# A change to a kernel

A Trainium2 kernel in raw Bass. Each change is traced through the code before it is run; then its result is given, and at the end why.

## The inputs

From the reference program:

~~~python
D_MODEL = 2048
BATCH = 1
SEQ = 256
DEPTH = 1
DEC_BATCH = 8
DEC_SEQ = 8
PAST_LEN = 1024
PAGE_SIZE = 128
N_HEADS = 16
HEAD_DIM = 64
KV_HEADS = 4
NSA_WIDTH = N_HEADS * HEAD_DIM
KV_WIDTH = KV_HEADS * HEAD_DIM
ROT_DIM = HEAD_DIM // 4
ROPE_THETA = 500000.0
L_CMP = 32
STRIDE = 16
CMP_R = L_CMP // STRIDE
CMP_HIDDEN = 128
L_SEL = 64
SEL_RATIO = L_SEL // STRIDE
SEL_INNER = (L_SEL - L_CMP) // STRIDE + 1
TOP_N = 16
WINDOW = 512
WIN_QB = 128
SEL_QB = 32
SGU_WIDTH = D_MODEL // 2
SGU_GROUPS = 8
SGU_GROUP_DIM = SGU_WIDTH // SGU_GROUPS
CHUNK = 128
MIX_WIDTH = NSA_WIDTH + SGU_WIDTH
IN_COLS = NSA_WIDTH + 6 * KV_WIDTH + 3 * N_HEADS + 2 * SGU_WIDTH
N_MEM = 256
MEM_HEADS = 4
MEM_HEAD_DIM = 128
MEM_WIDTH = MEM_HEADS * MEM_HEAD_DIM
N_GROUPS = 4
EXPERTS_PER_GROUP = 4
N_EXPERTS = N_GROUPS * EXPERTS_PER_GROUP
TOP_K_IN_GROUP = 2
EXPERT_FF = 512
EPS = 1e-6
NEG_INF = -1e30
BIG = 1e9
kernel_name = 'nsa_gmlp_hybrid_step'
~~~

The reference program's inputs, by name, type and shape:

~~~text
x_prompt: float32 [1, 256, 2048]
x_sample: float32 [8, 8, 2048]
cache_cmp_k: float32 [1, 80, 128, 4, 64]
cache_cmp_v: float32 [1, 80, 128, 4, 64]
cache_sel_k: float32 [1, 80, 128, 4, 64]
cache_sel_v: float32 [1, 80, 128, 4, 64]
cache_win_k: float32 [1, 8, 512, 4, 64]
cache_win_v: float32 [1, 8, 512, 4, 64]
cache_mem_k: float32 [1, 8, 256, 4, 128]
cache_mem_v: float32 [1, 8, 256, 4, 128]
page_table: int32 [8, 8]
mem_prompt: float32 [1, 256, 2048]
w_in: float32 [1, 2048, 4656]
g_attn_norm: float32 [1, 2048]
pe_cmp_k: float32 [1, 32, 64]
w_cmp_k1: float32 [1, 2048, 128]
w_cmp_k2: float32 [1, 128, 64]
pe_cmp_v: float32 [1, 32, 64]
w_cmp_v1: float32 [1, 2048, 128]
w_cmp_v2: float32 [1, 128, 64]
g_sgu_v: float32 [1, 1024]
w_sgu: float32 [1, 8, 128, 128]
b_sgu: float32 [1, 8, 128]
g_nsa_out: float32 [1, 1024]
g_sgu_out: float32 [1, 1024]
w_out: float32 [1, 2048, 2048]
g_mem_norm: float32 [1, 2048]
g_mem_src: float32 [1, 2048]
w_mem_q: float32 [1, 2048, 512]
w_mem_k: float32 [1, 2048, 512]
w_mem_v: float32 [1, 2048, 512]
w_mem_o: float32 [1, 512, 2048]
g_moe_norm: float32 [1, 2048]
w_router_group: float32 [1, 2048, 4]
w_router_expert: float32 [1, 2048, 16]
w_exp_gate: float32 [1, 16, 2048, 512]
w_exp_up: float32 [1, 16, 2048, 512]
w_exp_down: float32 [1, 16, 512, 2048]
g_final: float32 [2048]
~~~

## The kernel

This version passes the check below. Parts that the changes do not touch are left out, as marked.

~~~python
from contextlib import ExitStack, contextmanager
import concourse.bass as bass
import numpy as np
from concourse import mybir
F32 = mybir.dt.float32
I32 = mybir.dt.int32
ALU = mybir.AluOpType
ACT = mybir.ActivationFunctionType
AX = mybir.AxisListType.X
D = 2048
P = 128
KC = D // P
SEQ = 256
NB = 8
NT = 8
NS = NB * NT
PAST = 1024
PAGE = 128
NPG = PAST // PAGE
NH = 16
HD = 64
NG = 4
NJ = NH // NG
KVW = NG * HD
ROT = 16
STRIDE = 16
CH = 128
NSUB = PAST // STRIDE
NCS = NSUB - 1
NSUBP = SEQ // STRIDE
NCP = NSUBP - 1
STRIDE_ROWS = PAGE // STRIDE
LSEL = 64
NBLK = PAST // LSEL
WIN = 512
# ... lines 36 to 41 stand in the diff
MW = MH * MD
NE = 16
FF = 512
EPS = 1e-6
NEG = -1e30
HUGE = 3e38
SCALE = HD ** -0.5
MSCALE = MD ** -0.5
Q_COLS = 1024
Z_COLS = IN_COLS - Q_COLS
C_KC, C_VC, C_KS, C_VS, C_KW, C_VW, C_G, C_U, C_V = 0, 256, 512, 768, 1024, 1280, 1536, 1584, 2608
TILES = 3
TOK = SEQ + NS
TURNS_MAX = NE + 2 * (SEQ + NS) // NS
BLANK = 1 << 20
def shape_constants():
    p = np.arange(P)
    rows = np.zeros((TILES, P))
    rows[0], rows[1] = p, P + p
    rows[2] = PAST + p % NT
# ... lines 62 to 69 left out
    parts = {
# ... lines 71 to 89 left out
        "first": np.tile(4.0 - np.arange(4), (P, 1)),
        "tile_over": np.tile(np.array([-1.0, NS, 2 * NS, 3 * NS, 4 * NS]), (P, 1)),
        "before": np.tile((np.arange(NE)[None, :] < np.arange(NE)[:, None]).reshape(1, -1) * 1.0, (P, 1)),
# ... lines 93 to 110 left out
        self.sem, self.n, self.turn, self.eng = sem, 0, 0, None
# ... lines 112 to 114 left out
    def link(self, ins):
        self.n += 1
        ins.then_inc(self.sem, 1)
        self.eng.wait_ge(self.sem, self.turn + self.n)
# ... lines 119 to 124 left out
def trunk(nc, A, out, scratch, const_at):
    top = ExitStack()
    with top:
        def sb(scope, name, shape, dt=F32):
            return scope.enter_context(nc.sbuf_tensor(name, shape, dt))
        kept_sems, phase_sems = [], []
        def sem(name, keep=False):
            handle = nc.alloc_semaphore(name=name)
            (kept_sems if keep else phase_sems).append(handle)
            return handle
# ... lines 135 to 138 left out
        bank2 = [top.enter_context(nc.psum_tensor(f"bank2_{i}", [P, 1024], F32)) for i in range(4)]
        bank = [bank2[i // 2][:, 512 * (i % 2):512 * (i % 2) + 512] for i in range(8)]
# ... lines 141 to 143 left out
        const = sb(top, "const", [P, n_const])
        def cst(name, **dims):
            a, n = const_at[name]
# ... lines 147 to 152 stand in the diff
        gain_moe = sb(top, "gain_moe", [P, KC])
        gain_mix = sb(top, "gain_mix", [P, KC])
        mem_scope = top.enter_context(ExitStack())
        mem_kT = mem_scope.enter_context(nc.sbuf_tensor("mem_kT", [P, MH, NMEM], F32, side="right"))
        mem_kv = mem_scope.enter_context(nc.sbuf_tensor("mem_kv", [P, 2, 2 * MW], F32, side="right"))
        window_out = sem("window_out", True)
        w_view = lambda name: A[name][0].rearrange("(p c) n -> p c n", c=KC)
# ... lines 160 to 166 stand in the diff
            pool.indirect_dma_start(out=raw[:, u, :], out_offset=None,
                                    in_=A[("cache_cmp_k", "cache_cmp_v")[u]][0].rearrange("p (n s) g d -> (p n) (s g d)", s=STRIDE),
                                    in_offset=bass.IndirectOffsetOnAxis(ap=cmp_rows[:, i:i + 1], axis=0)).then_inc(raw_loaded[u], 16)
# ... lines 170 to 190 stand in the diff
            x_loaded = [sem(f"x_loaded{r}") for r in range(TILES)]
            wk_loaded = [sem(f"wk_loaded{q}") for q in range(4)]
            first_loaded, gain_loaded, wv_loaded, const_loaded, pages_in, pages_cast, pages_spread = (sem(x) for x in (
                "first_loaded", "gain_loaded", "wv_loaded", "const_loaded", "pages_in", "pages_cast", "pages_spread"))
            squared, scaled, rooted, normed, turned, drained, mem_made, mem_kept = (sem("start_" + x) for x in (
                "squared", "scaled", "rooted", "normed", "turned", "drained", "mem_made", "mem_kept"))
            NORMS = [(mem_x[:, r, :], P, mem_loaded[r], gain_src, hmT[:, :, r * P:(r + 1) * P], hn[:, r, :]) for r in range(2)] \
# ... lines 198 to 200 left out
            with nc.Block() as block:
                @block.sync
                def _(sp):
                    sp.dma_start(mem_x[:, 0, :], A["mem_prompt"][0, 0:P]).then_inc(mem_loaded[0], 16)
                    sp.dma_start(const[:, 0:P], A["const"][:, 0:P]).then_inc(first_loaded, 16)
                    sp.dma_start(gain_src[:, :], A["g_mem_src"][0].rearrange("(p c) -> p c", c=KC)).then_inc(first_loaded, 16)
                    sp.dma_start(mem_x[:, 1, :], A["mem_prompt"][0, P:2 * P]).then_inc(mem_loaded[1], 16)
                    for q in range(4):
                        sp.dma_start(wbuf[0][:, 4 * q:4 * q + 4, :], w_view("w_mem_k")[:, 4 * q:4 * q + 4, :]).then_inc(wk_loaded[q], 16)
                    for r in range(2):
                        sp.dma_start(x0[:, r, :], A["x_prompt"][0, r * P:(r + 1) * P, :]).then_inc(x_loaded[r], 16)
# ... lines 212 to 225 stand in the diff
                    for k, (src, rows, loaded, _, _, to) in enumerate(NORMS):
                        act.wait_ge(loaded, 16)
                        if k >= 3:
                            act.wait_ge(turned, 4 * (k - 2))
                        act.activation(to, src, ACT.Square, accum_out=ms[0:rows, k:k + 1]).then_inc(squared, 1)
                        act.wait_ge(scaled, k + 1)
                        act.activation(ms[0:rows, k:k + 1], ms[0:rows, k:k + 1], ACT.Sqrt).then_inc(rooted, 1)
# ... lines 233 to 236 left out
                def _(dve):
                    own = dve_steps.on(dve)
                    def normalise(k):
                        src, rows, _, _, _, to = NORMS[k]
# ... lines 241 to 246 left out
                    def drain(k):
                        _, rows, _, gain, dst, _ = NORMS[k]
# ... lines 249 to 267 left out
                def _(pe):
                    def turn(k):
                        _, rows, _, _, _, of = NORMS[k]
# ... lines 271 to 298 left out
                    pe.wait_ge(const_loaded, 16 * 5)
                    pe.wait_ge(pages_cast, 1)
                    pe.matmul(bank[7][:, 0:NB // 2], cst("page_of")[0:2 * NPG, :], pages_f[:, :], start=True, stop=True).then_inc(pages_spread, 1)
        Z = sb(attn, "Z", [P, TILES, Z_COLS])
        qT = sb(attn, "qT", [P, 8, TOK])
        qrT = sb(attn, "qrT", [P, 8, TOK])
        kT = sb(attn, "kT", [P, 4, TOK])
# ... lines 306 to 326 stand in the diff
                return P if r < 2 else NS
            def q_jobs(c):
                return [([(j, src[0:tok_rows(r), r, P * j:P * j + P]) for j in range(NJ)], tok_rows(r), dst[:, 4 * c:4 * c + 4, r * P:r * P + tok_rows(r)])
                        for r in range(TILES) for src, dst in ((QQ, qT), (QR, qrT))]
# ... lines 331 to 338 stand in the diff
                        eng.wait_ge(turned, k + 1)
                        copy(dst, bank[3 + 4 * v][:, :].rearrange("p (c r) -> p c r", c=4)[:, :, 0:rows]).then_inc(copied[v], 1)
            with nc.Block() as block:
                @block.sync
                def _(sp):
                    stored = [0]
                    def store(dst, src):
                        stored[0] += 1
                        sp.dma_start(dst, src).then_inc(state_out, 16)
# ... lines 348 to 354 left out
                    def window(kind, col):
                        state(kind, col)
                        for b in range(NB):
# ... lines 358 to 379 stand in the diff
                            for kind, col in (("sel_k", C_KS), ("sel_v", C_VS)):
                                state(kind, col)
                                state_s(kind, col)
# ... lines 383 to 385 left out
                        if done == KC_:
# ... lines 387 to 396 stand in the diff
                    sp.wait_ge(v_ready, TILES)
                    store(out["sgu_v_s"][0].rearrange("b t n -> (b t) n"), Z[0:NS, 2, C_V:C_V + SW])
                    sp.wait_ge(gated, 1)
                    sp.dma_start(scratch["gates"], Z[0:NS, 2, C_G:C_G + 48]).then_inc(gates_stored, 16)
                    sp.wait_ge(state_out, 16 * stored[0])
                @block.gpsimd
# ... lines 403 to 409 stand in the diff
                def _(pe):
# ... lines 411 to 438 stand in the diff
                            for j, src in blocks:
                                mm = pe.transpose(bank[3 + 4 * (k % 2)][:, j * P:j * P + rows], src, ident[0:rows, 0:rows])
                            mm.then_inc(turned, 1)
# ... lines 442 to 448 stand in the diff
                        for u in range(2):
                            for m in range(KC):
                                mm = pe.matmul(bank[7][0:1, P * u:P * u + P], peT[:, u, m:m + 1], w1[:, u, m, :], start=(m == 0), stop=(m == KC - 1))
                        mm.then_inc(pe_summed, 1)
                    def pe_columns():
                        pe.wait_ge(pe_kept, 1)
# ... lines 455 to 508 stand in the diff
                    own = dve_steps.on(dve)
                    cos2 = cst("cos2", to="p (r n) -> p r n", r=TILES)
                    sin2 = cst("sin2", to="p (r n) -> p r n", r=TILES)
                    def rope(x, r, heads):
                        a, b = (t[:, 0:heads * ROT].rearrange("p (h d) -> p h d", d=ROT) for t in (ta, tb))
                        over = lambda v, k: v.unsqueeze(1).to_broadcast([P, heads, k])
                        dve.tensor_tensor(a, x, over(cos2[:, r, :], ROT), ALU.mult)
# ... lines 516 to 556 stand in the diff
                    for u, row in enumerate((ta, tb)):
                        ins = dve.tensor_copy(row[0:1, :], bank[7][0:1, P * u:P * u + P])
                    ins.then_inc(pe_kept, 1)
# ... lines 560 to 577 left out
        with ExitStack() as scope:
            LEAD = 3
            rawg = sb(scope, "rawg", [P, 2, STRIDE * KVW // 2])
            x_odd = sb(scope, "x_odd", [P, LEAD, 2 * NG * NSUB // 2])
            d_even = sb(scope, "d_even", [P, LEAD, 2 * NG * NSUB // 2])
# ... lines 583 to 589 stand in the diff
            sub_turned, diffs_made, odds_kept = (sem(x) for x in ("sub_turned", "diffs_made", "odds_kept"))
# ... lines 591 to 599 left out
                return bank[4 + u][:, 0:8 * HALF], bank[4 + u][:, 8 * HALF:8 * HALF + 8 * ODD], bank[3 + 3 * u][:, 0:8 * HALF]
# ... lines 601 to 606 stand in the diff
                        sp.dma_start(gates_ht[h * NT:(h + 1) * NT, :, :],
                                     scratch["gates"][:, 3 * h:3 * h + 3].rearrange("(b t) c -> t b c", b=NB)).then_inc(gates_loaded, 16)
                    for u in range(2):
                        src = out[("cmp_k_p", "cmp_v_p")[u]][0, 0].rearrange("(n s) g d -> n (s g d)", s=STRIDE)
                        for v in range(2):
# ... lines 612 to 618 stand in the diff
                    for u in range(2):
                        pool.tensor_tensor(w_both[:, u, :, :], w1[:, u, 0:8, :], w1[:, u, 8:16, :], ALU.add).then_inc(w_summed, 1)
# ... lines 621 to 684 left out
                def regroup(eng, copy, v, turn):
# ... lines 686 to 692 left out
                    half = raw[0:n, u, v * 2048:v * 2048 + 2048]
# ... lines 694 to 726 left out
                def _(dve):
                    def block_part(n):
                        src, dst = ((qT, q_bd), (qrT, qr_bd))[n // 4]
# ... lines 730 to 755 left out
                    def keep(turn):
# ... lines 757 to 759 left out
                        if turn % 2 == 0:
                            n = NCP if prompt else 2 * NCS
                            for h in range(2):
                                rows = slice(64 * h, 64 * h + 64)
                                src = bank[7][rows, 0:NG * n].rearrange("p (c g n) -> p c g n", c=2, g=2)[:, :, h, :]
                                dst = kcT_p[rows, :, :] if prompt else kcT[rows, :, i * n:i * n + n]
# ... lines 766 to 801 left out
                sem("c_" + x) for x in ("scored", "centred", "exp", "prob", "grouped", "turned", "gated"))
# ... lines 803 to 1061 left out
        mix = mix_scope.enter_context(nc.sbuf_tensor("mix", [P, TILES, D], F32, side="right"))
# ... lines 1063 to 1268 left out
                    def take(n):
                        r, c, j = STEPS[n]
                        keys, u = (r + 1) * P, n % 2
                        causal = cst("causal", to="p (r k) -> p r k", r=2)[:, r, 0:keys]
                        dve.wait_ge(scored, n + 1)
                        if n >= 4:
                            dve.wait_ge(turned, G_BEFORE[n - 3])
                        for y in range(4):
                            ins = dve.tensor_tensor_reduce(out=maps[n % 4][:, y, 0:keys], in0=bank2[u][:, :].rearrange("p (y k) -> p y k", y=4)[:, y, 0:keys],
                                                           in1=causal, scale=-SCALE, scalar=HUGE, op0=ALU.add, op1=ALU.min,
                                                           accum_out=stat[:, n % 4, 0, y:y + 1])
                        ins.then_inc(s_taken, 1)
# ... lines 1281 to 1410 left out
        with ExitStack() as scope:
# ... lines 1412 to 1436 left out
            SCORES = [bank2[2][:, :], bank2[3][:, :], bank[3]]
# ... lines 1438 to 1508 left out
                    def product(to, hT, r, chunks, w):
                        for c in range(chunks):
                            if r < 2:
                                mm = pe.matmul(to, hT[:, c, r * P:r * P + P], w(c, slice(0, 512)), start=(c == 0), stop=(c == chunks - 1))
                                continue
                            for h in range(2):
                                mm = pe.matmul(to[64 * h:64 * h + 64, 0:256], hT[:, c, r * P:r * P + NS], w(c, slice(256 * h, 256 * h + 256)),
                                               start=(c == 0), stop=(c == chunks - 1))
                        return mm
# ... lines 1518 to 1824 left out
        with ExitStack() as scope:
            side = lambda scope, name, shape: scope.enter_context(nc.sbuf_tensor(name, shape, F32, side="right"))
            part = side(scope, "part", [P, TILES * P])
            PAIRS = 2 * TILES
# ... lines 1829 to 1940 left out
                    L(dve.tensor_tensor(prior[:, :, :], cst("before", to="p (e f) -> p e f", e=NE),
                                        tiles[:, :].unsqueeze(1).to_broadcast([P, NE, NE]), ALU.mult))
# ... lines 1943 to 1983 left out
            side = lambda name, shape, dt=F32: scope.enter_context(nc.sbuf_tensor(name, shape, dt, side="right"))
# ... lines 1985 to 2172 left out
                    def finish(k):
                        r = ORDER[k]
                        rows = slice(0, P if r < 2 else NS)
                        dve.wait_ge(squared, k + 1)
                        dve.tensor_scalar(ms[rows, r:r + 1], ms[rows, r:r + 1], 1.0 / D, EPS, ALU.mult, ALU.add).then_inc(scaled, 1)
                        dve.wait_ge(rooted, k + 1)
                        own.link(dve.reciprocal(ms[rows, r:r + 1], ms[rows, r:r + 1]))
                        if k == 0:
                            dve.wait_ge(gf_loaded, 16)
                        dve.scalar_tensor_tensor(out=x[rows, r, :], in0=x[rows, r, :], scalar=ms[rows, r:r + 1], in1=gf[rows],
                                                 op0=ALU.mult, op1=ALU.mult).then_inc(ready, 1)
# ... lines 2184 to 2211 left out
    const, const_at = shape_constants()
# ... lines 2213 to 2222 left out
~~~

## The check

Each version is built for the chip and then run in the instruction-level simulator with its race detector on. The run must end, and the outputs must be finite and agree with the reference within bounds. A version can fail by a data race, a semaphore race, a deadlock, NaN or inf, wrong values, a read of memory that it has not written, or a refusal by the build. The simulator fills memory that was never written with NaN and refuses most reads of bytes that still belong to an earlier tile.

## Change 1, to the kernel above

~~~diff
--- before.py
+++ after.py
@@ -36,6 +36,7 @@
 SW = 1024
 SG = 8
 IN_COLS = 4656
+IN_WIDE = 524
 NMEM = 256
 MH = 4
 MD = 128
@@ -147,6 +148,7 @@
             v = const[:, a:a + n]
             return v.rearrange(dims.pop("to"), **dims) if dims else v
         ident = cst("ident")
+        GAP_END = const_at["group"][0]
         gain_attn = sb(top, "gain_attn", [P, KC])
         gain_src = sb(top, "gain_src", [P, KC])
         gain_mem = sb(top, "gain_mem", [P, KC])
@@ -160,7 +162,8 @@
         cmp_rows = sb(top, "cmp_rows", [P, NB // 2], I32)
         attn = top.enter_context(ExitStack())
         raw_scope = top.enter_context(ExitStack())
-        raw = raw_scope.enter_context(nc.sbuf_tensor("raw", [P, 2, STRIDE * KVW], F32, side="right"))
+        raw_wide = raw_scope.enter_context(nc.sbuf_tensor("raw", [P, KC * IN_WIDE], F32, side="right"))
+        raw = raw_wide[:, 0:2 * STRIDE * KVW].rearrange("p (u n) -> p u n", u=2)
         raw_loaded = [sem(f"raw_loaded{u}", True) for u in range(2)]
         def gather_cmp(pool, turn):
             u, i = turn % 2, turn // 2
@@ -170,21 +173,27 @@
         w1_scope = top.enter_context(ExitStack())
         right = lambda name, shape: w1_scope.enter_context(nc.sbuf_tensor(name, shape, F32, side="right"))
         w1 = right("w1", [P, 2, KC, CH])
-        pe_rows, peT, pe_bias = right("pe_rows", [KC, 2, P]), right("peT", [P, 2, KC]), right("pe_bias", [P, 2])
+        pe_rows, peT, pe_bias = right("pe_rows", [P, 2, P]), right("peT", [P, 2, KC]), right("pe_bias", [P, 2])
         w2k, w2v = right("w2k", [P, P]), right("w2v", [P, HD])
         gates_stored = sem("gates_stored", True)
         in_scope = top.enter_context(ExitStack())
         hT = in_scope.enter_context(nc.sbuf_tensor("hT", [P, KC, TOK], F32, side="right"))
         wbuf = [raw[:, :, :].rearrange("p u (c n) -> p (u c) n", n=512),
-                in_scope.enter_context(nc.sbuf_tensor("w_in1", [P, KC, 512], F32, side="right"))]
+                in_scope.enter_context(nc.sbuf_tensor("w_in1", [P, KC * IN_WIDE], F32, side="right"))]
+        w_sum = wbuf[1][:, :].rearrange("p (t c n) -> p t c n", t=4, c=KC // 2)
+        wbuf[1] = wbuf[1][:, 0:KC * 512].rearrange("p (c n) -> p c n", n=512)
         w_in = w_view("w_in")
-        w_in_loaded = sem("w_in_loaded")
+        w_in_loaded = [sem(f"w_in_loaded{v}") for v in range(2)]
+        def load_in(sp, v, a, width):
+            rows = slice(8 * v, 8 * v + 8)
+            sp.dma_start(raw_wide[:, :].rearrange("p (c n) -> p c n", n=IN_WIDE)[:, rows, 0:width],
+                         w_in[:, rows, a:a + width]).then_inc(w_in_loaded[v], 16)
         with ExitStack() as scope:
             mem_x = sb(scope, "mem_x", [P, 2, D])
             x0 = sb(scope, "x0", [P, TILES, D])
             hn = sb(scope, "hn", [P, 3, D])
             hmT = sb(scope, "hmT", [P, KC, NMEM])
-            ms = sb(scope, "start_ms", [P, 5])
+            ms = const[:, P:P + 5]
             pages_T = sb(scope, "pages_T", [2 * NPG, NB // 2], I32)
             pages_f = sb(scope, "pages_f", [2 * NPG, NB // 2])
             mem_loaded = [sem(f"mem_loaded{r}") for r in range(2)]
@@ -212,14 +221,15 @@
                     sp.dma_start(x0[0:NS, 2, :], A["x_sample"].rearrange("b t n -> (b t) n")).then_inc(x_loaded[2], 16)
                     sp.dma_start(gain_attn[:, :], A["g_attn_norm"][0].rearrange("(p c) -> p c", c=KC)).then_inc(gain_loaded, 16)
                     sp.dma_start(wbuf[1][:, :, :], w_view("w_mem_v")).then_inc(wv_loaded, 16)
-                    sp.dma_start(const[:, P:], A["const"][:, P:]).then_inc(const_loaded, 16)
+                    sp.dma_start(const[:, GAP_END:], A["const"][:, GAP_END:]).then_inc(const_loaded, 16)
                     for dst, src in ((gain_mem, "g_mem_norm"), (gain_moe, "g_moe_norm")):
                         sp.dma_start(dst[:, :], A[src][0].rearrange("(p c) -> p c", c=KC)).then_inc(const_loaded, 16)
                     sp.dma_start(gain_mix[0:64, :], A["g_nsa_out"][0].rearrange("(p c) -> p c", c=KC)).then_inc(const_loaded, 16)
                     sp.dma_start(gain_mix[64:128, :], A["g_sgu_out"][0].rearrange("(p c) -> p c", c=KC)).then_inc(const_loaded, 16)
                     sp.dma_start(pages_T[:, :], A["page_table"].rearrange("(i u) n -> (u n) i", u=2), allow_slow_non_contiguous=True).then_inc(pages_in, 16)
                     sp.wait_ge(mem_made, 2)
-                    sp.dma_start(wbuf[0][:, :, :], w_in[:, :, 0:512]).then_inc(w_in_loaded, 16)
+                    for v in range(2):
+                        load_in(sp, v, 0, 512)
                     sp.wait_ge(const_loaded, 16 * 5)
                 @block.scalar
                 def _(act):
@@ -306,21 +316,25 @@
         with ExitStack() as scope:
             QQ, QR = (w1[:, :, :, :].rearrange("p u c n -> p (u c n)")[:, a:a + TILES * 512].rearrange("p (r n) -> p r n", n=512) for a in (0, TILES * 512))
             vgain = sb(scope, "vgain", [P, SW])
-            ta = sb(scope, "rope_a", [P, 128])
-            tb = sb(scope, "rope_b", [P, 128])
-            vjunk = sb(scope, "vjunk", [P, SW])
             vms = sb(scope, "vms", [P, TILES])
-            loaded = [w_in_loaded, sem("w_in_loaded1")]
-            ready = [sem(f"w_in_ready{u}") for u in range(2)]
-            taken_a, taken_d, roped, turned, v_squared, v_scaled, v_rooted, v_ready, gated, vgain_loaded, state_out, blank_q = (sem("w_in_" + x) for x in (
-                "taken_a", "taken_d", "roped", "turned", "v_squared", "v_scaled", "v_rooted", "v_ready", "gated", "vgain_loaded", "state_out", "blank_q"))
+            vjunk = QQ[:, 0:2, :].rearrange("p r n -> p (r n)")
+            gap = const[:, P:GAP_END]
+            ta, tb = gap[:, 0:128], gap[:, 128:256]
+            kept_p1, kept_p5, kept_u2, kept_u3 = (gap[:, a:a + IN_WIDE // 2] for a in range(256, 256 + 2 * IN_WIDE, IN_WIDE // 2))
+            s1 = sb(scope, "x_s1", [P, 2, 4, P])
+            s4 = sb(scope, "x_s4", [P, 2, 4, P])
+            s2 = mem_kv[:, :, 0:MW].rearrange("p v (c n) -> p v c n", n=P)
+            s3 = hT[:, 0:8, P:2 * P].rearrange("p (v c) n -> p v c n", v=2)
+            ready, kept, summed, w_summed, x_summed, k_out = (sem("w_in_" + x) for x in ("ready", "kept", "summed", "w_summed", "x_summed", "k_out"))
+            taken, roped, turned, v_squared, v_scaled, v_rooted, v_ready, gated, vgain_loaded, state_out, blank_q = (sem("w_in_" + x) for x in (
+                "taken", "roped", "turned", "v_squared", "v_scaled", "v_rooted", "v_ready", "gated", "vgain_loaded", "state_out", "blank_q"))
             copied = [sem(f"w_in_copied{v}") for v in range(2)]
             cw_loaded, pe_turned, pe_copied, pe_summed, pe_kept, pe_made = (sem(x) for x in (
                 "cw_loaded", "pe_turned", "pe_copied", "pe_summed", "pe_kept", "pe_made"))
-            GUV = [C_G, C_G + 420, C_G + 840, C_G + 1260, C_G + 1680, Z_COLS]
-            Q0, KS, Q1, KW, KC_, V2, V1, UV, GU, U1 = range(10)
+            GUV = [C_G, C_G + IN_WIDE, C_G + 2 * IN_WIDE, C_G + 3 * IN_WIDE, Z_COLS]
+            Q0, KS, Q1, KW, KC_, V1, UV, GU, U1 = range(9)
             COLS = {Q0: (0, 512), Q1: (512, 512), KS: (Q_COLS + C_KS, 512), KW: (Q_COLS + C_KW, 512), KC_: (Q_COLS + C_KC, 512)}
-            for n, k in ((V2, 4), (V1, 3), (UV, 2), (U1, 1), (GU, 0)):
+            for n, k in ((V1, 3), (UV, 2), (U1, 1), (GU, 0)):
                 COLS[n] = (Q_COLS + GUV[k], GUV[k + 1] - GUV[k])
             NT_IN = len(COLS)
             def tok_rows(r):
@@ -331,8 +345,22 @@
             k_jobs = [([(n, Z[0:tok_rows(r), r, col:col + P]) for n, col in enumerate((C_KS, C_KS + P, C_KW, C_KW + P))], tok_rows(r),
                        kT[:, :, r * P:r * P + tok_rows(r)]) for r in range(TILES)]
             m_jobs = [([(h, mem_kv[:, r, h * MD:(h + 1) * MD]) for h in range(MH)], P, mem_kT[:, :, r * P:(r + 1) * P]) for r in range(2)]
-            JOBS = {KS: m_jobs + q_jobs(0), KW: q_jobs(1), KC_: k_jobs}
-            J_BEFORE = {n: sum(len(JOBS.get(m, ())) for m in range(n)) for n in range(NT_IN + 1)}
+            FIRST = -1
+            JOBS = {FIRST: m_jobs, KS: q_jobs(0), KW: q_jobs(1), KC_: k_jobs}
+            J_BEFORE = {n: sum(len(JOBS.get(m, ())) for m in range(FIRST, n)) for n in range(FIRST, NT_IN + 1)}
+            THIRD, P1, P2, P5, P6, P3, P7, P4 = range(1, 9)
+            K_THIRD, K_P1, K_P5, K_U2, K_U3 = range(1, 6)
+            C11, C12, C22, C21 = range(1, 5)
+            T1, T2, T3, T4 = range(1, 5)
+            made = lambda n, product: 8 * n + product
+            copied_out = lambda n, what: 5 * n + what
+            added = lambda n, what: 4 * n + what
+            def half_of(n, r, h):
+                half = COLS[n][1] // 2
+                if n in (Q0, Q1):
+                    return QQ[0:tok_rows(r), r, :].rearrange("p (j g d) -> p g j d", j=NJ, d=HD)[:, h], lambda v: v.rearrange("p (j d) -> p j d", d=HD)
+                z = COLS[n][0] - Q_COLS + h * half
+                return Z[0:tok_rows(r), r, z:z + half], lambda v: v
             def copy_jobs(eng, copy, v, n):
                 for k, (_, rows, dst) in enumerate(JOBS.get(n, ()), J_BEFORE[n]):
                     if k % 2 == v:
@@ -358,22 +386,23 @@
                             store(out[kind + "_s"][0, b, WIN - NT:WIN].rearrange("t g d -> t (g d)"),
                                   Z[b * NT:(b + 1) * NT, 2, col:col + KVW])
                     def load(n):
-                        a, width = COLS[n]
-                        if n >= 2:
-                            sp.wait_ge(ready[n % 2], TILES * (n // 2))
-                        sp.dma_start(wbuf[n % 2][:, :, 0:width], w_in[:, :, a:a + width]).then_inc(loaded[n % 2], 16)
-                    load(1)
+                        sp.wait_ge(ready, made(n - 1, P1))
+                        sp.wait_ge(w_summed, added(n - 1, T3))
+                        load_in(sp, 0, *COLS[n])
+                        sp.wait_ge(ready, made(n - 1, P3))
+                        sp.wait_ge(w_summed, added(n - 1, T4))
+                        load_in(sp, 1, *COLS[n])
+                    for r in range(2):
+                        sp.dma_start(out["mem_k_p"][0, 0, r * P:(r + 1) * P].rearrange("r h d -> r (h d)"), mem_kv[:, r, 0:MW]).then_inc(k_out, 16)
                     sp.dma_start(vgain[:, :], A["g_sgu_v"][0].partition_broadcast(P)).then_inc(vgain_loaded, 16)
-                    for n, kind in enumerate(("mem_k_p", "mem_v_p")):
-                        for r in range(2):
-                            store(out[kind][0, 0, r * P:(r + 1) * P].rearrange("r h d -> r (h d)"),
-                                  mem_kv[:, r, n * MW:(n + 1) * MW])
-                    for n in range(2, NT_IN):
+                    for r in range(2):
+                        store(out["mem_v_p"][0, 0, r * P:(r + 1) * P].rearrange("r h d -> r (h d)"), mem_kv[:, r, MW:2 * MW])
+                    for n in range(1, NT_IN):
                         load(n)
                         done = n - 2
                         if done in (KS, KW, KC_):
-                            sp.wait_ge(taken_a, done + 1)
-                            sp.wait_ge(taken_d, done + 1)
+                            sp.wait_ge(kept, copied_out(done, K_THIRD))
+                            sp.wait_ge(summed, added(done, C21))
                             if done != KC_:
                                 sp.wait_ge(roped, done + 1)
                         if done == KS:
@@ -387,10 +416,11 @@
                             for kind, col in (("cmp_k", C_KC), ("cmp_v", C_VC)):
                                 state(kind, col)
                                 state_s(kind, col)
-                        if n == V1:
+                        if n == U1:
+                            sp.wait_ge(v_squared, TILES)
                             for u, kind in enumerate("kv"):
                                 sp.dma_start(w1[:, u, :, :], A[f"w_cmp_{kind}1"][0].rearrange("(m p) h -> p m h", p=P)).then_inc(cw_loaded, 16)
-                                sp.dma_start(pe_rows[:, u, :], A[f"pe_cmp_{kind}"][0].rearrange("(m l) d -> m (l d)", m=KC)).then_inc(cw_loaded, 16)
+                                sp.dma_start(pe_rows[0:KC, u, :], A[f"pe_cmp_{kind}"][0].rearrange("(m l) d -> m (l d)", m=KC)).then_inc(cw_loaded, 16)
                             for h in range(2):
                                 sp.dma_start(w2k[:, HD * h:HD * h + HD], A["w_cmp_k2"][0]).then_inc(cw_loaded, 16)
                             sp.dma_start(w2v[:, :], A["w_cmp_v2"][0]).then_inc(cw_loaded, 16)
@@ -403,7 +433,8 @@
                 def _(pool):
                     pool.memset(QQ[NS:P, 2, :], 0.0).then_inc(blank_q, 1)
                     pool.memset(Z[NS:P, 2, :], 0.0).then_inc(blank_q, 1)
-                    pool.wait_ge(ready[0], TILES * (NT_IN // 2))
+                    pool.wait_ge(ready, made(NT_IN - 1, P3))
+                    pool.wait_ge(w_summed, added(NT_IN - 1, T4))
                     for turn in range(2):
                         gather_cmp(pool, turn)
                 @block.tensor
@@ -411,28 +442,47 @@
                     def multiply(n):
                         u, width = n % 2, COLS[n][1]
                         half = width // 2
-                        pe.wait_ge(loaded[u], n // 2 * 16 + 16)
+                        w = raw_wide[:, :].rearrange("p (c n) -> p c n", n=IN_WIDE)
+                        a, b, c_ = (bank[4 * u + k][:, 0:half] for k in range(3))
+                        def product(to, left, right, start=True):
+                            for c in range(8):
+                                mm = pe.matmul(to, left(c), right(c), start=(start and c == 0), stop=(c == 7), skip_group_check=True)
+                            mm.then_inc(ready, 1)
                         if n >= 2:
-                            pe.wait_ge(taken_a, n - 1)
-                            if n - 2 <= KC_:
-                                pe.wait_ge(taken_d, n - 1)
-                        for r in range(TILES):
-                            for c in range(KC):
-                                w = wbuf[u][:, c, 0:width]
-                                if n in (Q0, Q1):
-                                    w = w.rearrange("p (g j d) -> p j g d", g=2, j=NJ)
-                                if r < 2:
-                                    mm = pe.matmul(bank[4 * u + r][:, 0:width], hT[:, c, r * P:(r + 1) * P], w, start=(c == 0), stop=(c == KC - 1))
-                                    continue
-                                for h in range(2):
-                                    part = w[:, 2 * h:2 * h + 2] if n in (Q0, Q1) else w[:, h * half:(h + 1) * half]
-                                    mm = pe.matmul(bank[4 * u + r][64 * h:64 * h + 64, 0:half], hT[:, c, r * P:r * P + NS], part,
-                                                   start=(c == 0), stop=(c == KC - 1))
-                            mm.then_inc(ready[u], 1)
+                            pe.wait_ge(summed, added(n - 2, C12))
+                        for c in range(KC):
+                            if c % 8 == 0:
+                                pe.wait_ge(w_in_loaded[c // 8], 16 * n + 16)
+                            for h in range(2):
+                                mm = pe.matmul(b[64 * h:64 * h + 64, :], hT[:, c, 2 * P:2 * P + NS], w[:, c, h * half:(h + 1) * half],
+                                               start=(c == 0), stop=(c == KC - 1))
+                        mm.then_inc(ready, 1)
+                        if n >= 2:
+                            pe.wait_ge(kept, copied_out(n - 2, K_U3))
+                        product(a, lambda c: hT[:, c, 0:P], lambda c: w[:, c, 0:half])
+                        if n >= 2:
+                            pe.wait_ge(summed, added(n - 2, C21))
+                        product(c_, lambda c: hT[:, 8 + c, 0:P], lambda c: w[:, 8 + c, 0:half])
+                        pe.wait_ge(x_summed, 4)
+                        pe.wait_ge(kept, copied_out(n, K_THIRD))
+                        pe.wait_ge(w_summed, added(n, T1))
+                        product(b, lambda c: s1[:, c // 4, c % 4, :], lambda c: w_sum[:, 0, c, 0:half])
+                        pe.wait_ge(kept, copied_out(n, K_P1))
+                        pe.wait_ge(w_summed, added(n, T2))
+                        product(a, lambda c: s2[:, c // 4, c % 4, :], lambda c: w_sum[:, 1, c, 0:half], start=False)
+                        pe.wait_ge(kept, copied_out(n, K_P5))
+                        product(b, lambda c: s4[:, c // 4, c % 4, :], lambda c: w[:, 8 + c, half:width], start=False)
+                        pe.wait_ge(kept, copied_out(n, K_U2))
+                        pe.wait_ge(w_summed, added(n, T3))
+                        product(a, lambda c: s3[:, c // 4, c % 4, :], lambda c: w_sum[:, 2, c, 0:half], start=False)
+                        pe.wait_ge(summed, added(n, C11))
+                        pe.wait_ge(w_summed, added(n, T4))
+                        product(c_, lambda c: hT[:, 8 + c, P:2 * P], lambda c: w_sum[:, 3, c, 0:half])
                     def turn_blocks(n):
                         for k, (blocks, rows, _) in enumerate(JOBS.get(n, ()), J_BEFORE[n]):
-                            if k == J_BEFORE[n] + (len(m_jobs) if n == KS else 0):
-                                pe.wait_ge(taken_a, n)
+                            if k == J_BEFORE[n] and n != FIRST:
+                                pe.wait_ge(kept, copied_out(n - 1, K_THIRD))
+                                pe.wait_ge(summed, added(n - 1, C21))
                                 pe.wait_ge(roped, n)
                             if k >= 2:
                                 pe.wait_ge(copied[k % 2], k // 2)
@@ -442,7 +492,7 @@
                     def pe_terms():
                         pe.wait_ge(cw_loaded, 16 * 7)
                         for u in range(2):
-                            mm = pe.transpose(bank[3][:, 16 * u:16 * u + KC], pe_rows[:, u, :], ident[0:KC, 0:KC])
+                            mm = pe.transpose(bank[3][:, 16 * u:16 * u + KC], pe_rows[0:KC, u, :], ident[0:KC, 0:KC])
                         mm.then_inc(pe_turned, 1)
                     def pe_sums():
                         pe.wait_ge(pe_copied, 1)
@@ -455,54 +505,68 @@
                         for u, row in enumerate((ta, tb)):
                             mm = pe.matmul(bank[3][:, 64 + u:65 + u], row[0:1, :], cst("ones")[0:1, 0:1], start=True, stop=True)
                         mm.then_inc(pe_made, 1)
+                    turn_blocks(FIRST)
                     for n in range(NT_IN):
                         multiply(n)
                         turn_blocks(n)
-                        if n == UV:
-                            pe_terms()
-                        if n == GU:
-                            pe_sums()
+                    pe_terms()
+                    pe_sums()
                     pe_columns()
                 @block.scalar
                 def _(act):
                     own = act_steps.on(act)
                     act.wait_ge(blank_q, 2)
-                    act.wait_ge(ready[0], 1)
+                    act.wait_ge(ready, 1)
                     for cache, dst in (("cache_win_k", "win_k_s"), ("cache_win_v", "win_v_s")):
                         act.dma_start(out[dst][0, :, 0:WIN - NT].rearrange("b (s t) g d -> b s (t g d)", s=NT),
                                       A[cache][0, :, NT:WIN].rearrange("b (s t) g d -> b s (t g d)", s=NT)).then_inc(window_out, 16)
                     def take(n):
-                        u, (a, width) = n % 2, COLS[n]
-                        z, half = a - Q_COLS, width // 2
-                        for r in (0, 2) if n in (KS, KW, KC_) else range(TILES):
-                            act.wait_ge(ready[u], TILES * (n // 2) + r + 1)
-                            src = bank[4 * u + r]
-                            if n == Q1 and r == 0:
-                                act.wait_ge(turned, J_BEFORE[KS + 1])
-                                act.wait_ge(taken_d, KS + 1)
-                            if n in (Q0, Q1):
-                                dst = QQ[:, r, :]
-                            else:
-                                dst = Z[:, r, z:z + width]
-                            pieces = [(dst, src[:, 0:width])] if r < 2 else [(dst[0:NS, 0:half], src[0:NS, 0:half]), (dst[0:NS, half:width], src[NS:P, 0:half])]
-                            for to, of in pieces:
-                                ins = act.activation(to, of, ACT.Gelu_apprx_tanh) if n > KC_ and n != GU else act.copy(to, of)
-                        ins.then_inc(taken_a, 1)
-                    for n in range(NT_IN):
-                        take(n)
+                        u, width = n % 2, COLS[n][1]
+                        half = width // 2
+                        a, b = (bank[4 * u + k][:, 0:half] for k in range(2))
+                        gelu = n > KC_ and n != GU
+                        act.wait_ge(ready, made(n, THIRD))
+                        if n == Q1:
+                            act.wait_ge(turned, J_BEFORE[KS + 1])
+                            act.wait_ge(roped, KS + 1)
+                        for h in range(2):
+                            to, shaped = half_of(n, 2, h)
+                            of = shaped(b[64 * h:64 * h + 64, :])
+                            ins = act.activation(to, of, ACT.Gelu_apprx_tanh) if gelu else act.copy(to, of)
+                        ins.then_inc(kept, 1)
+                        act.wait_ge(ready, made(n, P1))
+                        if n:
+                            act.wait_ge(summed, added(n - 1, C21))
+                        act.copy(kept_p1[:, 0:half], a).then_inc(kept, 1)
+                        act.wait_ge(ready, made(n, P5))
+                        act.copy(kept_p5[:, 0:half], b).then_inc(kept, 1)
+                        act.wait_ge(ready, made(n, P6))
+                        act.copy(kept_u2[:, 0:half], a).then_inc(kept, 1)
+                        act.wait_ge(ready, made(n, P7))
+                        act.copy(kept_u3[:, 0:half], a).then_inc(kept, 1)
+                    def finish(n):
+                        act.wait_ge(summed, added(n, C21))
+                        if n == GU:
+                            act.activation(Z[:, :, C_U:GUV[1]], Z[:, :, C_U:GUV[1]], ACT.Gelu_apprx_tanh)
+                            act.activation(Z[:, :, C_G:C_G + 48], Z[:, :, C_G:C_G + 48], ACT.Sigmoid).then_inc(gated, 1)
+                            return
+                        z, width = COLS[n][0] - Q_COLS, COLS[n][1]
+                        act.activation(Z[:, 0:2, z:z + width], Z[:, 0:2, z:z + width], ACT.Gelu_apprx_tanh).then_inc(taken, 1)
                         if n == UV:
-                            act.wait_ge(taken_a, n + 1)
+                            act.wait_ge(taken, 2)
                             for r in range(TILES):
                                 if r:
                                     act.wait_ge(v_squared, r)
-                                act.activation(vjunk[:, :], Z[:, r, C_V:C_V + SW], ACT.Square,
+                                act.activation(vjunk, Z[:, r, C_V:C_V + SW], ACT.Square,
                                                accum_out=vms[:, r:r + 1]).then_inc(v_squared, 1)
+                    copy_jobs(act, act.copy, 0, FIRST)
+                    for n in range(NT_IN):
+                        take(n)
+                        if n == GU:
                             act.wait_ge(v_scaled, 1)
                             act.activation(vms[:, :], vms[:, :], ACT.Sqrt).then_inc(v_rooted, 1)
-                        if n == GU:
-                            act.wait_ge(taken_a, n + 1)
-                            act.activation(Z[:, :, C_U:GUV[1]], Z[:, :, C_U:GUV[1]], ACT.Gelu_apprx_tanh)
-                            act.activation(Z[:, :, C_G:C_G + 48], Z[:, :, C_G:C_G + 48], ACT.Sigmoid).then_inc(gated, 1)
+                        if n > KC_:
+                            finish(n)
                         copy_jobs(act, act.copy, 0, n)
                 @block.vector
                 def _(dve):
@@ -516,41 +580,92 @@
                         dve.tensor_tensor(b[:, :, 0:8], x[:, :, 8:16], over(sin2[:, r, 0:8], 8), ALU.mult)
                         own.link(dve.tensor_tensor(b[:, :, 8:16], x[:, :, 0:8], over(sin2[:, r, 8:16], 8), ALU.mult))
                         own.link(dve.tensor_tensor(x, a, b, ALU.add))
+                    def sum_tokens():
+                        first = hT[:, 0:8, 0:P].rearrange("p (v c) n -> p v c n", v=2)
+                        second = hT[:, 8:16, 0:P].rearrange("p (v c) n -> p v c n", v=2)
+                        last = hT[:, 8:16, P:2 * P].rearrange("p (v c) n -> p v c n", v=2)
+                        dve.tensor_tensor(s1[:, :, :, :], s3, last, ALU.add).then_inc(x_summed, 1)
+                        dve.wait_ge(x_summed, 1)
+                        dve.tensor_tensor(s3, first, s3, ALU.subtract).then_inc(x_summed, 1)
+                        dve.wait_ge(turned, len(m_jobs))
+                        dve.wait_ge(k_out, 32)
+                        dve.tensor_tensor(s2, s1[:, :, :, :], first, ALU.subtract).then_inc(x_summed, 1)
+                        dve.wait_ge(x_summed, 3)
+                        dve.tensor_tensor(s4[:, :, :, :], second, s2, ALU.subtract).then_inc(x_summed, 1)
+                    def sum_weights(n):
+                        width = COLS[n][1]
+                        half = width // 2
+                        w = raw_wide[:, :].rearrange("p (k c n) -> p k c n", k=2, n=IN_WIDE)
+                        part = lambda k, h: w[:, k, :, h * half:(h + 1) * half]
+                        t = lambda k: w_sum[:, k, :, 0:half]
+                        dve.wait_ge(w_in_loaded[0], 16 * n + 16)
+                        if n:
+                            dve.wait_ge(ready, made(n - 1, P5))
+                        dve.tensor_tensor(t(0), part(0, 1), part(0, 0), ALU.subtract).then_inc(w_summed, 1)
+                        dve.wait_ge(w_in_loaded[1], 16 * n + 16)
+                        if n:
+                            dve.wait_ge(ready, made(n - 1, P6))
+                        dve.wait_ge(w_summed, added(n, T1))
+                        dve.tensor_tensor(t(1), part(1, 1), t(0), ALU.subtract).then_inc(w_summed, 1)
+                        if n:
+                            dve.wait_ge(ready, made(n - 1, P7))
+                        dve.tensor_tensor(t(2), part(1, 1), part(0, 1), ALU.subtract).then_inc(w_summed, 1)
+                        if n:
+                            dve.wait_ge(ready, made(n - 1, P4))
+                        dve.wait_ge(w_summed, added(n, T2))
+                        dve.tensor_tensor(t(3), t(1), part(1, 0), ALU.subtract).then_inc(w_summed, 1)
+                    def add_up(n):
+                        u, half = n % 2, COLS[n][1] // 2
+                        b, c_ = (bank[4 * u + k][:, 0:half] for k in (1, 2))
+                        p1, p5, u2, u3 = (v[:, 0:half] for v in (kept_p1, kept_p5, kept_u2, kept_u3))
+                        def out_to(r, h, x, y, op):
+                            to, shaped = half_of(n, r, h)
+                            return dve.tensor_tensor(to, shaped(x), shaped(y), op).then_inc(summed, 1)
+                        dve.wait_ge(kept, copied_out(n, K_P1))
+                        dve.wait_ge(ready, made(n, P2))
+                        out_to(0, 0, c_, p1, ALU.add)
+                        dve.wait_ge(kept, copied_out(n, K_U2))
+                        dve.wait_ge(ready, made(n, P3))
+                        out_to(0, 1, b, u2, ALU.add)
+                        dve.wait_ge(kept, copied_out(n, K_U3))
+                        out_to(1, 1, u3, p5, ALU.add)
+                        dve.wait_ge(ready, made(n, P4))
+                        out_to(1, 0, u3, c_, ALU.subtract)
                     def take(n):
-                        u, (a, width) = n % 2, COLS[n]
-                        z = a - Q_COLS
+                        dve.wait_ge(kept, copied_out(n, K_THIRD))
+                        dve.wait_ge(summed, added(n, C21))
                         if n in (Q0, Q1):
-                            if n == Q1:
-                                dve.wait_ge(turned, J_BEFORE[KS + 1])
-                            dve.wait_ge(taken_a, n + 1)
-                            dve.tensor_copy(QR[:, :, :], QQ[:, :, :]).then_inc(taken_d, 1)
-                            dve.wait_ge(taken_d, n + 1)
+                            own.link(dve.tensor_copy(QR[:, :, :], QQ[:, :, :]))
                             for r in range(TILES):
                                 rope(QR[:, r, :].rearrange("p (h d) -> p h d", d=HD)[:, :, 0:ROT], r, 2 * NJ)
-                        else:
-                            dve.wait_ge(ready[u], TILES * (n // 2) + 2)
-                            dve.tensor_copy(Z[:, 1, z:z + width], bank[4 * u + 1][:, 0:width]).then_inc(taken_d, 1)
-                            if n == KC_:
-                                return
-                            dve.wait_ge(taken_d, n + 1)
-                            dve.wait_ge(taken_a, n + 1)
+                        elif n != KC_:
+                            z = COLS[n][0] - Q_COLS
                             for r in range(TILES):
                                 rope(Z[:, r, z:z + KVW].rearrange("p (h d) -> p h d", d=HD)[:, :, 0:ROT], r, NG)
                         dve.sem_inc(roped, 1)
                     dve.wait_ge(blank_q, 2)
+                    copy_jobs(dve, dve.tensor_copy, 1, FIRST)
+                    sum_tokens()
                     for n in range(NT_IN):
-                        if n <= KC_:
-                            take(n)
-                        copy_jobs(dve, dve.tensor_copy, 1, n)
-                    dve.wait_ge(v_squared, TILES)
-                    dve.tensor_scalar(vms[:, :], vms[:, :], 1.0 / SW, EPS, ALU.mult, ALU.add).then_inc(v_scaled, 1)
-                    dve.wait_ge(v_rooted, 1)
-                    own.link(dve.reciprocal(vms[:, :], vms[:, :]))
-                    dve.wait_ge(vgain_loaded, 16)
-                    for r in range(TILES):
-                        v = Z[:, r, C_V:C_V + SW]
-                        dve.scalar_tensor_tensor(out=v, in0=v, scalar=vms[:, r:r + 1], in1=vgain[:, :],
-                                                 op0=ALU.mult, op1=ALU.mult).then_inc(v_ready, 1)
+                        sum_weights(n)
+                        if 1 <= n <= KC_ + 1:
+                            take(n - 1)
+                        if n - 1 in JOBS and n - 1 != FIRST:
+                            copy_jobs(dve, dve.tensor_copy, 1, n - 1)
+                        if n == Q1:
+                            dve.wait_ge(turned, J_BEFORE[KS + 1])
+                        if n == U1:
+                            dve.wait_ge(v_rooted, 1)
+                            own.link(dve.reciprocal(vms[:, :], vms[:, :]))
+                            dve.wait_ge(vgain_loaded, 16)
+                            for r in range(TILES):
+                                v = Z[:, r, C_V:C_V + SW]
+                                dve.scalar_tensor_tensor(out=v, in0=v, scalar=vms[:, r:r + 1], in1=vgain[:, :],
+                                                         op0=ALU.mult, op1=ALU.mult).then_inc(v_ready, 1)
+                        add_up(n)
+                        if n == GU:
+                            dve.wait_ge(v_squared, TILES)
+                            dve.tensor_scalar(vms[:, :], vms[:, :], 1.0 / SW, EPS, ALU.mult, ALU.add).then_inc(v_scaled, 1)
                     dve.wait_ge(pe_turned, 1)
                     dve.tensor_copy(peT[:, :, :], bank[3][:, 0:32].rearrange("p (u m) -> p u m", u=2)).then_inc(pe_copied, 1)
                     dve.wait_ge(pe_summed, 1)
@@ -583,7 +698,7 @@
             d_odd = sb(scope, "d_odd", [P, LEAD, 2 * NG * (NSUB // 2 - 1)])
             w_both = sb(scope, "w_both", [P, 2, KC // 2, CH])
             hid = sb(scope, "hid", [P, 504])
-            shared_kept = sb(scope, "shared_kept", [P, 2 * NG * NSUB // 2])
+            shared_kept = pe_rows[:, :, :].rearrange("p u n -> p (u n)")
             pages_loaded, gates_loaded, bd_zero, w_summed = (sem(x) for x in ("pages_loaded", "gates_loaded", "bd_zero", "w_summed"))
             prompt_loaded = [sem(f"prompt_loaded{u}") for u in range(2)]
             regrouped = [sem(f"regrouped{v}") for v in range(2)]
@@ -601,6 +716,7 @@
             with nc.Block() as block:
                 @block.sync
                 def _(sp):
+                    sp.dma_start(const[:, P:GAP_END], A["const"][:, P:GAP_END]).then_inc(pages_loaded, 16)
                     sp.dma_start(pages[:, :], A["page_table"].rearrange("b n -> (b n)").unsqueeze(0)).then_inc(pages_loaded, 16)
                     sp.wait_ge(gates_stored, 16)
                     for h in range(NH):
@@ -612,7 +728,7 @@
                             sp.wait_ge(regrouped[v], NB + u - 1)
                         sp.dma_start(raw[0:NSUBP, u, :], src).then_inc(prompt_loaded[u], 16)
                     sp.wait_ge(gates_loaded, 16 * NH)
-                    sp.wait_ge(pages_loaded, 16)
+                    sp.wait_ge(pages_loaded, 32)
                     first_pages.extend(ids_of(sp, 0))
                 @block.gpsimd
                 def _(pool):
~~~

### Trace

1. Diff inventory, in order.
- `IN_WIDE = 524`; `GAP_END = const_at["group"][0]`.
- `raw_wide` is [P, 8384], with `raw` a view of its first 8192 columns.
- `pe_rows` is widened to [P, 2, P]; `w_in1` becomes 8384 wide with view `w_sum` [P, 4, 8, 262].
- `w_in_loaded` becomes two semaphores fed by `load_in`; `ms` moves into const columns 128..132, and the const load skips the gap.
- The projection block gets `s1..s4`, four kept strips, semaphores `ready/kept/summed/w_summed/x_summed/k_out/taken`, nine column tiles and `FIRST` jobs.
- Sync, Pool, PE, ACT and DVE programs are rewritten around seven half products.
- The next scope aliases `shared_kept` on `pe_rows`, reloads the gap, and waits `pages_loaded` for 32.

2. Column tiles. Z_COLS = 4656-1024 = 3632 and 3632-1536 = 2096 = 4*524, so GUV = 1536, 2060, 2584, 3108, 3632. COLS has nine entries. V starts at 2608, so V1 and UV cover it. The largest half is 262 fp32, inside one 2 KiB bank. `w_sum`: 8384/(4*8) = 262, consistent.

3. Is the algebra right? With A11, A12, A21, A22 as token and K halves: s1 = A21+A22, s3 = A11-A21, s2 = s1-A11, s4 = A12-s2. Weights: t0 = B12-B11, t1 = B22-t0, t2 = B22-B12, t3 = t1-B21. Bank a holds P1, then +P6, then +P7. Bank b holds P5, then +P3. Bank c_ holds P2, later P4. C11 = P2+P1, C12 = (P5+P3)+U2, C22 = U3+P5, C21 = U3-P4. This is the Winograd scheme without a sign error. Rounding grows slightly but stays fp32.

4. Accumulation bits. P6, P7 and P3 use `start=False` after a finished group. The Trainium skill's PSUM page says a matmul without `first_mm` adds where bits are set, and a `first_mm` in that bank and quadrant clears them. Between P1 and P7 nothing else writes bank 4u; between P5 and P3 nothing writes 4u+1. Transposes go to banks 3 and 7. The additions hold. The tail product's two halves write partitions 0:64 and 64:128 of b, separate quadrants.

5. PE bank reuse. Count order THIRD, P1, P2, P5, P6, P3, P7, P4 = 1..8 equals issue order. P5 over b waits `copied_out(n, K_THIRD)`; P6 waits K_P1; P3 waits K_P5; P7 waits K_U2; P4 waits C11. For tile n on n-2's banks: b waits C12, a waits K_U3, c_ waits C21. Each last reader is named.

6. Weight buffer. Tile 1, rows 0:8: readers are THIRD, P1, T1, T3; load waits `ready` 2 and `w_summed` 3. Rows 8:16: THIRD, P2, P3, T2, T3, T4; load waits `ready` 6 and `w_summed` 4. Tile 8: 58 and 31, then 62 and 32. Each `w_in_loaded[v]` has one load in flight, since the next is issued only after consumers waited for the previous 16n+16. Pool's gather waits `made(8, P3)` and `added(8, T4)`; P4 reads only `w_sum` and hT.

7. DVE sums. t0 overwrite waits P5(n-1), t1 waits P6, t2 P7, t3 P4. t0 is read by T2 and t1 by T4 behind `w_summed` waits. T4(n-1)'s read of t1 finished before P4(n-1), which `add_up(n-1)` awaited. s2 lands in `mem_kv[:, :, 0:MW]`: transposes end at `turned` 2, stores at `k_out` 32. The V half is untouched; any later use of the K half would stand in left-out lines, with `mem_kT` holding the transposed copy.

8. Kept strips. ACT overwrites `kept_p1` only after `summed` reached C21(n-1), so all four are free. Strips start at 256, 518, 780, 1042 and end at 1304 within the gap; `ta`, `tb` use 0:256. The gap's width and its constants are in left-out lines.

9. Query layout. Formerly PSUM held (j g d). Now half h is g = h, and `half_of` writes `p (j g d) -> p g j d` at [:, h] from (j d). Same placement. Every DVE two-input op has at most one PSUM operand and SBUF inputs starting at partition 0.

10. Jobs. J_BEFORE: FIRST 0, then 2, 2, 8, 8, 14, 17. Job k waits `copied[k%2]` at k//2. Could DVE's delayed copies deadlock? Iteration 2: `sum_weights(2)` needs load(2), which needs only tile 1 products; `take(1)`; copies for jobs 3, 5, 7; then `turned` 8. PE's `turn_blocks(1)` needs `roped` 1, given in iteration 1. ACT copies after its `take(1)`. All progress. ACT `take(Q1)` waits `roped` 2, given in iteration 2. Iteration 5 takes KC_ and copies its jobs after PE's `turn_blocks(4)`. `roped` after KC_ is 5, and no printed wait is upset.

11. QQ and QR overwrites. `add_up(2)` follows `turned` 8, and QR is recopied in iteration 3. `vjunk` over QQ is written in `finish(UV)` after summed(6, C21), which follows the KW transposes on PE. w1 loads over it wait `v_squared` 3 at n = U1. The three squares are chained.

12. Gating tail. `finish(V1)` and `finish(UV)` bring `taken` to 2. Tail rows were activated in `take`; tile GU is plain-copied and activated once in `finish`. v_squared 3 (ACT tile 6), v_scaled (DVE tile 7), v_rooted (ACT tile 7), reciprocal (DVE tile 8): no cycle, since ACT completes take(7) before waiting v_scaled. SP's loads 7 and 8 do not depend on `v_scaled`, `v_rooted` or the reciprocal. Position terms come last; banks 3 and 7 were copied out before `kept` and `summed` counts that PE has awaited. `cw_loaded` has 7 increments.

13. Constants and space. `ms` lies in the gap, which the const load avoids. `cos2`, `sin2`, `ones` and `page_of` must lie past `group`; the offsets are left out. The reload is in the next block and SP awaits 32 in all; waits on `pages_loaded` in other engines' left-out lines cannot be seen. `shared_kept` needs 256 columns, and `pe_rows` gives 256 on 128 partitions. Printed start buffers total about 50018 words of 53248; the projection scope is about 49909. The const width is unseen, so no total can be formed, but the start scope grew by only about 1.5 KB.

14. Weighing. No fault follows from printed lines. The riskiest new access is the in-place accumulation and copying of bank a, closed by `pe.wait_ge(kept, copied_out(n, K_P1))` and its K_U2 twin. Residual risk lies in the unseen order of constants, in space, and in the later use of `mem_kv`. The forecast is that the version passes.

Verdict before the run: it passes the check (chance of passing: 82 in 100).

### Result

The version passed the check. It also gave the right result on a Trainium2 chip.

## Why change 1 passed

A near version failed with a data race:

~~~text
RaceCondition: Single-core race (core 0)
WRITE(raw) without proper synchronization with prior op READ(raw) which is PE instruction #594, but this WRITE is only synchronized with PE instructions through #593. The current op is SDMA packets on HWDGE queue of SP (qSPDynamicHW) engines 0,1,2,3,4,5,6,7,8,9,10,11,12,13,14,15 (#40 on engine 0).
Prior Instruction I-1048 :  PE Matmult wait:S[w_in_summed]>=12 out=[dt.float32@bank2_1_set:[[1024, 128], [1, 256]]] in=[dt.float32@raw_set+4096:[[8384, 128], [1, 256]], dt.float32@hT_set+2560:[[5120, 128], [1, 128]]] start_tensor_calc=True stop_tensor_calc=False tile_size=(128, 128) tile_position=(0, 0) 
[cut]
~~~

From that version to this one (the hunks that bear on the fault; 2 others are left out):

~~~diff
--- before.py
+++ after.py
@@ -187,5 +187,5 @@
         def load_in(sp, v, a, width):
             rows = slice(8 * v, 8 * v + 8)
-            sp.dma_start(raw_wide[:, 0:KC * width].rearrange("p (c n) -> p c n", n=width)[:, rows, :],
+            sp.dma_start(raw_wide[:, :].rearrange("p (c n) -> p c n", n=IN_WIDE)[:, rows, 0:width],
                          w_in[:, rows, a:a + width]).then_inc(w_in_loaded[v], 16)
         with ExitStack() as scope:
@@ -443,5 +443,5 @@
                         u, width = n % 2, COLS[n][1]
                         half = width // 2
-                        w = raw_wide[:, 0:KC * width].rearrange("p (c n) -> p c n", n=width)
+                        w = raw_wide[:, :].rearrange("p (c n) -> p c n", n=IN_WIDE)
                         a, b, c_ = (bank[4 * u + k][:, 0:half] for k in range(3))
                         def product(to, left, right, start=True):
@@ -595,5 +596,5 @@
                         width = COLS[n][1]
                         half = width // 2
-                        w = raw_wide[:, 0:KC * width].rearrange("p (k c n) -> p k c n", k=2, n=width)
+                        w = raw_wide[:, :].rearrange("p (k c n) -> p k c n", k=2, n=IN_WIDE)
                         part = lambda k, h: w[:, k, :, h * half:(h + 1) * half]
                         t = lambda k: w_sum[:, k, :, 0:half]
~~~

`load` overwrites the weights in two halves, and the first waits only for `made(n - 1, P1)` and `added(n - 1, T3)`. At that point P2 and T4 may still read rows 8:16. This is safe only if rows 0:8 of every tile end before rows 8:16 of the tile before. `raw_wide[:, :].rearrange("p (c n) -> p c n", n=IN_WIDE)` ensures that: row 8 always starts at word 8*524 = 4192.

The near version packed rows by `width`. At KC_ (n = 4, width 512) row 8 started at 4096, while V1's first half (width 524) wrote words 0 to 4191. That overwrote 96 words of row 8. The message fits: the read is `raw_set+4096`, 256 wide, with `hT_set+2560` = 8*320, so chunk 8 and P2's first matmul. `w_in_summed>=12` is `added(2, C21)`, so n = 4, and `bank2_1` holds bank 2, its `c_`. PE was ordered through #593, the end of P1, and #594 was not. The message does not name the load; by its width and wait it is likely `load(5)`'s first half. By the code, T4 (`part(1, 0)`) was equally exposed. This is the only change from 512 to 524.

The overlap rule comes from code and message. A hunk left out here also moves `act.wait_ge(v_scaled, 1)`. Placed before ACT's `take(GU)` it would make a cycle, since DVE raises `v_scaled` only after `add_up(GU)`; that move was not run alone.

The trace in hindsight. Step 6 decided it, but incompletely: its waits, 2/3 and 6/4, then 58/31 and 62/32, are right, yet it took rows 0:8 and 8:16 of successive tiles as disjoint without computing the pitch. Step 14 put the main risk in bank a, not there.
Step 10, "load(2), which needs only tile 1 products": false; it also waits for `w_summed` 7, then 8. No cycle follows.
Step 13, "total about 50018 words": the printed buffers give 50110; 80 words of gains and 12 of `cmp_rows`, `pages_T` and `pages_f` were omitted. "about 49909" is 49993 for the same kind of omission (80 and 4).
Steps 7, 8 and 13 rested on left-out lines: `mem_kv` use, the gap and constant order, space, and waits on `pages_loaded`. The pass settles them for this build and run.

To carry over. When a buffer is refilled in parts under separate waits and the tile width varies, compute each part's first and last word at the width change, and check the new part against readers of the old tile that its wait does not cover.
